# A change to a kernel

A Trainium2 kernel in raw Bass. Each change is traced through the code before it is run; then its result is given, and at the end why.

## The inputs

From the reference program:

~~~python
D_MODEL = 1024
BATCH = 1
SEQ = 1024
DEPTH = 2
DEC_BATCH = 1
DEC_SEQ = 64
PAST_LEN = 2048
CHUNK = 64
N_EVEN = (DEPTH + 1) // 2
N_ODD = DEPTH // 2
HEAD_DIM = 64
Q_BLOCK = 128
LN_EPS = 1e-5
ALPHA = (2 * DEPTH) ** 0.25
BETA = (8 * DEPTH) ** -0.25
D_FF = 4 * D_MODEL
A_HEADS = 8
A_KV_HEADS = 2
A_GROUP = A_HEADS // A_KV_HEADS
WINDOW = 128
WIN_CHUNKS = WINDOW // CHUNK
B_HEADS = 8
B_WIDTH = B_HEADS * HEAD_DIM
W_LORA = 64
A_LORA = 64
G_LORA = 128
B_COLS = 3 * B_WIDTH + W_LORA + A_LORA + G_LORA
RWKV_GN_EPS = 64e-5
C_HEADS = 4
C_VDIM = 2 * HEAD_DIM
C_WIDTH = C_HEADS * C_VDIM
D_HEADS = 8
D_KV_HEADS = 2
D_GROUP = D_HEADS // D_KV_HEADS
IDX_HEADS = 8
IDX_DIM = 64
TOPK_MAX = 256
EVEN_SPLIT = [A_HEADS * HEAD_DIM, A_KV_HEADS * HEAD_DIM, A_KV_HEADS * HEAD_DIM, B_COLS]
COLS_E = sum(EVEN_SPLIT)
COLS_O = sum(ODD_SPLIT)
D_MIX_E = A_HEADS * HEAD_DIM + B_WIDTH
D_MIX_O = C_WIDTH + D_HEADS * HEAD_DIM
kernel_name = 'chunk_streaming_hybrid_encoder_step'
~~~

The reference program's inputs, by name, type and shape:

~~~text
x_prompt: float32 [1, 1024, 1024]
x_sample: float32 [1, 64, 1024]
cache_a_k: float32 [1, 1, 128, 2, 64]
cache_a_v: float32 [1, 1, 128, 2, 64]
state_b_shift: float32 [1, 1, 1, 1792]
state_b_wkv: float32 [1, 1, 8, 64, 64]
cache_c_k: float32 [1, 1, 2048, 4, 2, 64]
cache_c_v: float32 [1, 1, 2048, 4, 128]
cache_d_k: float32 [1, 1, 2048, 2, 64]
cache_d_v: float32 [1, 1, 2048, 2, 64]
cache_d_kidx: float32 [1, 1, 2048, 64]
w_in_even: float32 [1, 1024, 2560]
sink_a: float32 [1, 8]
mu_b: float32 [1, 1792]
w0_b: float32 [1, 512]
w_up_b: float32 [1, 64, 512]
a0_b: float32 [1, 512]
a_up_b: float32 [1, 64, 512]
g_up_b: float32 [1, 128, 512]
k_k_b: float32 [1, 512]
k_a_b: float32 [1, 512]
r_k_b: float32 [1, 8, 64]
lnx_g_b: float32 [1, 512]
lnx_b_b: float32 [1, 512]
w_out_even: float32 [1, 1024, 1024]
w_in_odd: float32 [1, 1024, 2888]
lam_q1_c: float32 [1, 64]
lam_k1_c: float32 [1, 64]
lam_q2_c: float32 [1, 64]
lam_k2_c: float32 [1, 64]
subln_g_c: float32 [1, 128]
w_out_odd: float32 [1, 1024, 1024]
ln_mix_g: float32 [2, 1024]
ln_mix_b: float32 [2, 1024]
ln_ffn_g: float32 [2, 1024]
ln_ffn_b: float32 [2, 1024]
w_ff_up: float32 [2, 1024, 4096]
w_ff_down: float32 [2, 4096, 1024]
~~~

## The kernel

This version passes the check below. Parts that the changes do not touch are left out, as marked.

~~~python
import math
import numpy as np
import concourse.bass as bass
from concourse import mybir
F32 = mybir.dt.float32
F32R = mybir.dt.float32r
F16 = mybir.dt.float16
BF16 = mybir.dt.bfloat16
ALU = mybir.AluOpType
ACT = mybir.ActivationFunctionType
AX = mybir.AxisListType
D = 1024
KD = D // 128
TP = 1024
TS = 64
TE = TP + TS
NB = 3
TB = -(-TE // (2 * NB)) * 2
T = NB * TB
# ... lines 20 to 43 left out
CONST = {}
# ... lines 45 to 49 left out
    CONST[_n] = (_at, _c)
    _at += _c
NCONST = _at
# ... lines 53 to 87 left out
class Steps:
    def __init__(self, nc, name, steps):
        self.sem, self.steps, self.at = nc.alloc_semaphore(name), list(steps), 0
# ... lines 91 to 98 left out
def ds(start, n):
    return bass.ds(start, n) if not isinstance(start, int) else slice(start, start + n)
# ... lines 101 to 111 left out
def bank(m, b):
    return m.ps[:, b * 512:(b + 1) * 512]
def linear_out(m, buf):
    return m.ps[:, buf * 2048:(buf + 1) * 2048].rearrange("p (b t) -> p b t", b=4)[:, 0:NB, 0:TB]
def heads4(ap):
    return ap.rearrange("p (h c) -> p h c", h=4)
SLOTS = 4
# ... lines 119 to 124 stand in the diff
        m.rounded[key] = m.nc.alloc_sbuf_tensor_at(f"rounded_{ap.offset}_{size}", [128, over + size], F32R,
                                                   offset=m.arena_at + 4 * (ap.offset - over))
    whole = m.rounded[key][:, over:over + size]
    return whole if len(ap.shape) == 2 else whole.rearrange("p (k c) -> p k c", k=ap.shape[1])
class Ring:
    def __init__(self, m):
        nc, self.m = m.nc, m
        self.loaded = [nc.alloc_semaphore(f"weights_loaded{s}") for s in range(SLOTS)]
# ... lines 133 to 136 left out
        self.x_high, self.x_split = nc.alloc_semaphore("operand_high"), nc.alloc_semaphore("operand_split")
        self.next = (0, [0] * SLOTS, 0, 0)
    def begin(self, at, ndma, pieces, tiles):
        self.pieces, self.loads, self.operands, self.tiles = self.next
        self.ndma = ndma
        self.next = (self.pieces + pieces,
                     [n + len(range(s, pieces, SLOTS)) * ndma * 16 for s, n in enumerate(self.loads)],
                     self.operands + 8, self.tiles + tiles)
        arena = self.m.arena
        self.low = arena[:, at:at + SLOTS * 1024].rearrange("p (s k c) -> p s k c", s=SLOTS, k=8)
        self.high = arena[:, at + SLOTS * 1024:at + RING].rearrange("p (s k c) -> p s k c", s=HIGHS, k=8)
        return self
    def load(self, sp, at, u, first, pairs):
        if not first or u >= SLOTS:
            sp.wait_ge(self.used, at + (self.pieces + u + 1 - SLOTS))
        for dst, src in pairs(self.low[:, u % SLOTS]):
            sp.dma_start(dst, src).then_inc(self.loaded[u % SLOTS], 16)
    def split(self, dve, at, fills, u, first):
        nc, m = self.m.nc, self.m
        low, high = self.low[:, u % SLOTS], self.high[:, u % HIGHS]
        dve.wait_ge(self.loaded[u % SLOTS], fills * 16 * self.ndma + (self.loads[u % SLOTS] + (u // SLOTS + 1) * 16 * self.ndma))
        if not first or u >= HIGHS:
            dve.wait_ge(self.used, at + (self.pieces + u + 1 - HIGHS))
        nc.vector.tensor_copy(rounded(m, high), low).then_inc(self.weights_high, 1)
        dve.wait_ge(self.weights_high, at + (self.pieces + u + 1))
        nc.vector.tensor_tensor(rounded(m, low), low, rounded(m, high), ALU.subtract).then_inc(self.weights_split, 1)
    def multiply(self, pe, at, u, x_high, x_low, ready=None):
        nc, m = self.m.nc, self.m
        pe.wait_ge(self.weights_split, at + (self.pieces + u + 1))
        low, high = self.low[:, u % SLOTS], self.high[:, u % HIGHS]
# ... lines 167 to 177 left out
def linear(m, name, tiles, loads, ndma, parts, operand, evacuate, on_vector=False, then=None, norm=None):
# ... lines 179 to 181 left out
    ring = m.linears.begin(m.ring, ndma, tiles, tiles)
    high = m.high.rearrange("p (k t) -> p k t", k=8)
    with nc.Block() as block:
        @block.sync
        def _(sp):
            def fill(i, first):
                for u in range(per):
                    ring.load(sp, i * per, u, first, lambda slot: loads(i, u, slot))
            repeat(sp, parts, fill)
        @block.gpsimd
        def _(pool):
            if on_vector:
                for u in range(tiles):
                    sum_square(m, u)
        @block.tensor
        def _(pe):
            if norm:
                norm.tensor(pe)
            def multiply(i, first):
                for u in range(per):
                    if norm and first and u == 1:
                        norm.scales_read(pe)
                    if not first or u >= 2:
                        pe.wait_ge(ring.freed, i * per + (ring.tiles + u - 1))
                    ready = (lambda k: pe.wait_ge(ring.x_split, ring.operands + k + 1)) if first and u == 0 else None
                    ring.multiply(pe, i * per, u, lambda k: high[:, k, :], operand, ready)
            repeat(pe, [(0, 1), (1, rounds)], multiply)
        def leave(engine, i, u):
            engine.wait_ge(ring.used, i * per + (ring.pieces + u + 1))
            evacuate(engine, i * per + u, linear_out(m, u % 2)).then_inc(ring.freed, 1)
            if then:
                engine.wait_ge(ring.freed, i * per + (ring.tiles + u + 1))
                then(i * per + u)
        @block.scalar
        def _(act):
            if norm:
                norm.scalar(act, ring, high)
            else:
                for k in range(8):
                    nc.scalar.activation(rounded(m, high[:, k, :]), operand(k), ACT.Copy).then_inc(ring.x_high, 1)
            if on_vector:
                for u in range(tiles):
                    act.wait_ge(ring.freed, ring.tiles + u + 1)
                    square_tile(m, m.x[:, u, :], u)
            else:
                repeat(act, [(0, 1), (1, rounds)], lambda i, first: [leave(act, i, u) for u in range(per)])
        @block.vector
        def _(dve):
            if norm:
                norm.vector(dve, ring, high, lambda: ring.split(dve, 0, 0, 0, True))
            def body(i, first):
                for u in range(per):
                    if not (norm and first and u == 0):
                        ring.split(dve, i * per, i, u, first)
                    if first and u == 0 and not norm:
                        for k in range(8):
                            dve.wait_ge(ring.x_high, ring.operands + k + 1)
                            nc.vector.tensor_tensor(rounded(m, operand(k)), operand(k), rounded(m, high[:, k, :]),
                                                    ALU.subtract)\
                                .then_inc(ring.x_split, 1)
# ... lines 242 to 249 left out
def sum_tile(m, tile, u):
# ... lines 251 to 253 left out
    else:
        nc.vector.wait_ge(m.tile_summed, m.tiles_summed)
        nc.vector.tensor_tensor(m.sum, m.sum, tile, ALU.add).then_inc(m.tile_summed, 1)
# ... lines 257 to 262 left out
def sum_square(m, u):
# ... lines 264 to 267 left out
    else:
        nc.gpsimd.wait_ge(m.square_summed, m.squares + u)
        nc.gpsimd.tensor_tensor(m.square_sum, m.square_sum, m.squares_of[:, u % 2, :], ALU.add)\
            .then_inc(m.square_summed, 1)
def place_sums(m, tiles):
# ... lines 273 to 281 stand in the diff
def halves(slot, src):
    return [(slot[:, 0:4], src[:, 0:4]), (slot[:, 4:8], src[:, 4:8])]
def grouped_columns(slot, w, base, a):
# ... lines 285 to 297 stand in the diff
    lastc = m.arena[:, at + 2 * T + 28:at + 2 * T + 56]
    lastr = m.arena[:, at + 2 * T + 64:at + 2 * T + 192]
    assert at + 2 * T + 192 <= m.limit - 8 * T
    shifts = 14
# ... lines 302 to 318 stand in the diff
                    .then_inc(stored, 16)
            sp.wait_ge(stored, 32)
        @block.tensor
        def _(pe):
# ... lines 323 to 337 stand in the diff
                    .then_inc(ring.freed, 1)
        @block.vector
        def _(dve):
            def shift(j):
                x, d = p[:, EVEN_TILES[j], :], diff[:, j % 2]
                dve.wait_ge(ring.freed, ring.tiles + j + 1)
                nc.vector.tensor_copy(lastc[:, j:j + 1], x[:, TP - 1:TP])
                nc.vector.tensor_copy(lastc[:, 14 + j:15 + j], x[:, TE - 1:TE])
                nc.vector.tensor_scalar(edge[:, j, 0:1], x[:, 0:1], -1.0, None, ALU.mult)
                nc.vector.tensor_tensor(edge[:, j, 1:2], m.col(ROWS["shift"] + j), x[:, TP:TP + 1], ALU.subtract)\
                    .then_inc(*S.step(f"edge{j}"))
                nc.vector.tensor_tensor(d[:, 1:T], x[:, 0:T - 1], x[:, 1:T], ALU.subtract).then_inc(*S.step(f"diff{j}"))
                dve.wait_ge(S.sem, S.done(0, f"diff{j}"))
                nc.vector.tensor_copy(d[:, 0:T:TP], edge[:, j, :]).then_inc(*S.step(f"first{j}"))
                dve.wait_ge(S.sem, S.done(0, f"first{j}"))
# ... lines 353 to 364 stand in the diff
            nc.vector.tensor_copy(lastr[0:28, :], bank(m, 3)[0:28, 0:128]).then_inc(last_moved, 1)
def tile_of(p, tile):
    if isinstance(tile, int):
        return p[:, tile, :]
    return p[:, ds(tile, 1), :].rearrange("p a t -> p (a t)")
ODD_TILES = ([("idx", 2816, 17)] + [("ck", 512 + 128 * a, 4 + a) for a in range(4)] + [("dk", 2048, 16)]
# ... lines 371 to 373 left out
ODD_TURNED = [u for u, (name, _, _) in enumerate(ODD_TILES) if name in ("idx", "ck", "dk", "cv", "dv")]
def project_odd(m, norm):
    nc, io = m.nc, m.io
    w = weight_view(io["w_in_odd"][0])
    rest = m.arena[:, m.after_x + 18 * T:m.after_x + 18 * T + 9 * 640 + 72]
# ... lines 379 to 382 left out
    tiles = len(ODD_TILES)
    ring = m.linears.begin(m.ring, 2, tiles, tiles)
    high = m.high.rearrange("p (k t) -> p k t", k=8)
    norm.dest = p[:, 8:16, :]
    kept, values_stored = nc.alloc_semaphore("x1_kept"), nc.alloc_semaphore("values_stored")
    stored = [nc.alloc_semaphore(f"rows_stored{i}") for i in range(2)]
    turned, rows = nc.alloc_semaphore("rows_turned_pe"), nc.alloc_semaphore("rows_moved")
# ... lines 390 to 392 left out
    groups = [(0, 4), (4, 8), (8, 9)]
    staged = [p[:, 14 + i, 0:512].rearrange("p (t c) -> p t c", t=4) for i in range(2)]
    def loads(u, slot):
        name, at, _ = ODD_TILES[u]
        if name == "idx":
            return [(slot[:, :, 0:72], w[:, :, at:at + 72]), (slot[:, :, 72:128], w[:, :, 0:56])]
        if name == "dq":
            return grouped_columns(slot, w, 1536, at // 64)
        return halves(slot, w[:, :, at:at + 128])
# ... lines 402 to 409 left out
    with nc.Block() as block:
        @block.sync
        def _(sp):
# ... lines 413 to 434 left out
            for u in range(tiles):
                ring.load(sp, 0, u, True, lambda slot: loads(u, slot))
                if u == 3:
                    sp.wait_ge(ring.x_high, ring.operands + 8)
                    sp.dma_start(io["x_kept"], p[:, 8:16, :].rearrange("p k t -> p (k t)")).then_inc(kept, 16)
# ... lines 440 to 442 left out
                if v == keys[0]:
                    sp.wait_ge(turned, group_at(v, 2) + 1)
# ... lines 445 to 450 left out
            for i in range(2):
                sp.wait_ge(stored[i], 16 * len(keys) * len(groups) // 2)
            sp.wait_ge(values_stored, 16 * 4)
        @block.tensor
        def _(pe):
            norm.tensor(pe)
            def turn(u, g):
# ... lines 458 to 461 left out
                pe.wait_ge(ring.freed, ring.tiles + u + 1)
                wide = 72 if name == "idx" else 128
                a, z = groups[g]
                for t in range(a, z):
                    tokens = slice(t * 128, min(t * 128 + 128, TE))
                    last = nc.tensor.transpose(bank(m, 3 + 4 * (n % 2))[0:tokens.stop - tokens.start,
                                                                        (t - a) * 128:(t - a) * 128 + wide],
                                               p[0:wide, tile, tokens], m.c("ident")[0:wide, 0:wide])
                last.then_inc(turned, 1)
            for u in range(tiles):
                if u == 1:
                    norm.scales_read(pe)
                if u >= 2:
                    pe.wait_ge(ring.freed, ring.tiles + u - 1)
                def ready(k):
                    if u == 0:
                        pe.wait_ge(ring.x_split, ring.operands + k + 1)
# ... lines 479 to 482 left out
        def _(act):
# ... lines 484 to 486 left out
            for u in range(tiles):
                name, _, tile = ODD_TILES[u]
                if name == "cv" and tile == 8:
                    act.wait_ge(kept, 16)
                if name == "iq":
                    act.wait_ge(turned, group_at(ODD_TURNED[-1], 2) + 1)
                    for i in range(2):
                        act.wait_ge(stored[i], 16 * len(keys) * len(groups) // 2)
                act.wait_ge(ring.used, ring.pieces + u + 1)
                nc.scalar.activation(blocks(p[:, tile, :]), linear_out(m, u % 2), ACT.Copy).then_inc(ring.freed, 1)
# ... lines 497 to 542 left out
def project_out(m, name, w, mixed, grouped):
# ... lines 544 to 546 left out
    def loads(i, u, slot):
        cols = ds(i * 512 + 128 * u, 128)
        return [(slot[0:64, grouped:grouped + 4], by_group[0][:, :, cols]),
                (slot[64:128, grouped:grouped + 4], by_group[1][:, :, cols]),
                (slot[:, plain:plain + 4], rows[:, plain:plain + 4, cols])]
    place_sums(m, m.p[:, 8 + grouped:12 + grouped, :])
    linear(m, name, 8, loads, 3, [(0, 1), (1, 2)], mixed, add_residual(m), on_vector=True,
           then=lambda tile: sum_tile(m, m.x[:, tile, :], tile))
def mlp(m, layer, norm):
# ... lines 556 to 560 left out
    m.acc, high, hidden, hidden_high = (m.arena[:, w + n * 8 * T:w + (n + 1) * 8 * T]
                                        .rearrange("p (k t) -> p k t", k=8) for n in range(4))
    assert w + 32 * T + RING <= m.limit
    ring = m.linears.begin(w + 32 * T, 2, 64, 0)
# ... lines 565 to 569 left out
    with nc.Block() as block:
        @block.sync
        def _(sp):
            def fill(q, first):
                for u in range(8):
                    ring.load(sp, q * 16, u, first,
                              lambda slot: halves(slot, up[:, :, ds(q * D + 128 * u, 128)]))
                for u in range(8):
                    ring.load(sp, q * 16, 8 + u, first,
                              lambda slot: halves(slot, down[:, ds(q * 8, 8), 128 * u:128 * u + 128]))
            repeat(sp, quarters, fill)
        @block.gpsimd
        def _(pool):
            for u in range(8):
                sum_square(m, u)
        @block.tensor
        def _(pe):
            norm.tensor(pe)
            def multiply(q, first):
                for u in range(8):
# ... lines 590 to 595 left out
                    ready = (lambda k: pe.wait_ge(ring.x_split, ring.operands + k + 1)) if first and u == 0 else None
                    ring.multiply(pe, q * 16, u, lambda k: high[:, k, :], lambda k: m.x[:, k, :], ready)
                for u in range(8):
# ... lines 599 to 602 left out
                    ready = (lambda k: pe.wait_ge(hidden_split, q * 8 + (had + k + 1))) if u == 0 else None
# ... lines 604 to 620 left out
        def _(dve):
            def split_hidden(q, u):
                dve.wait_ge(squared, q * 8 + (had + u + 1))
                nc.vector.tensor_copy(rounded(m, hidden_high[:, u, :]), hidden[:, u, :]).then_inc(hidden_rounded, 1)
                dve.wait_ge(hidden_rounded, q * 8 + (had + u + 1))
                nc.vector.tensor_tensor(rounded(m, hidden[:, u, :]), hidden[:, u, :],
                                        rounded(m, hidden_high[:, u, :]),
                                        ALU.subtract).then_inc(hidden_split, 1)
            def add(q, u):
                dve.wait_ge(ring.used, q * 16 + (ring.pieces + 9 + u))
                acc = blocks(m.acc[:, u, :])
                if isinstance(q, int) and q == 0:
                    nc.vector.scalar_tensor_tensor(out=acc, in0=acc, scalar=ALPHA, in1=linear_out(m, u % 2),
                                                   op0=ALU.mult, op1=ALU.add).then_inc(added, 1)
                else:
                    nc.vector.tensor_tensor(acc, acc, linear_out(m, u % 2), ALU.add).then_inc(added, 1)
# ... lines 637 to 652 left out
class Norm:
    def __init__(self, m, name, gain, shift, source=None, split=True):
        nc = m.nc
        self.m, self.gain, self.shift, self.split = m, gain, shift, split
# ... lines 657 to 688 left out
    def scalar(self, act, ring=None, high=None):
# ... lines 690 to 696 left out
        for k in range(8):
# ... lines 698 to 700 left out
            if self.split:
                act.wait_ge(self.G.sem, self.G.done(0, f"g{k}"))
                nc.scalar.activation(rounded(m, high[:, k, :]), self.dest[:, k, :], ACT.Copy).then_inc(ring.x_high, 1)
    def vector(self, dve, ring=None, high=None, early=None):
# ... lines 705 to 712 left out
        def low(k):
            dve.wait_ge(ring.x_high, ring.operands + k + 1)
            tt(rounded(m, m.x[:, k, :]), self.dest[:, k, :], rounded(m, high[:, k, :]), ALU.subtract)\
                .then_inc(ring.x_split, 1)
# ... lines 717 to 720 left out
        tt(self.small[:, 1, :], self.sums[:, 1, 0:9], self.small[:, 0, :], ALU.subtract).then_inc(*self.V.step("var"))
# ... lines 722 to 728 left out
        nc.vector.scalar_tensor_tensor(out=self.diag, in0=m.c("ident").unsqueeze(1).to_broadcast([128, 9, 128]),
# ... lines 730 to 737 left out
        for k in range(8):
            normal(k)
            if self.split and k >= 2:
                low(k - 2)
# ... lines 742 to 769 stand in the diff
            n = 0
            for name, src, count in by_rows:
                act.dma_start(rows[ROWS[name]:ROWS[name] + count, :],
                              src[0].rearrange("(k p) -> k p", p=128)).then_inc(params, 16)
# ... lines 774 to 779 left out
                act.dma_start(rows[ROWS[name]:ROWS[name] + 16, :],
                              io[src].rearrange("l (k p) -> (l k) p", p=128)).then_inc(params, 16)
            act.dma_start(m.sink, io["sink_a"].partition_broadcast(128).rearrange("p a h -> p (a h)"))\
               .then_inc(sinks, 16)
# ... lines 784 to 811 stand in the diff
                    at = (t % 2) * 1024 + k * 128
                    last = nc.tensor.transpose(m.ps[:, at:at + n], natural[0:n, t, k * 128:(k + 1) * 128],
                                               m.c("ident")[0:n, 0:n])
                last.then_inc(turned, 1)
            pe.wait_ge(params, 16 * 14)
            nc.tensor.transpose(bank(m, 4)[:, 0:128], rows, m.c("ident")).then_inc(turned, 1)
def window_attention(m):
    nc, io = m.nc, m.io
    w = m.work
# ... lines 821 to 830 left out
    top, low, total, sink_e, inv = (st[:, 8 * n:8 * n + 8] for n in range(5))
# ... lines 832 to 836 left out
    with nc.Block() as block:
# ... lines 838 to 853 left out
        def _(pool):
            nc.gpsimd.memset(qz, 0.0)
            join(m, pool, m.joined)
        @block.tensor
        def _(pe):
            def turn(bk, src, n, name):
                nc.tensor.transpose(bank(m, bk)[0:n, 0:128], src, m.c("ident")).then_inc(*pre.step(name))
            for t in range(9):
                n = 128 if t < 8 else TS
                if t >= 4:
                    pe.wait_ge(prev.sem, prev.done(0, f"v{t - 4}"))
                turn(t % 4, vT[:, t * 128:t * 128 + n], n, f"v{t}")
            pe.wait_ge(cached, 32)
            turn(4, kcache, 128, "kc")
            turn(5, kT[:, TP - 128:TP], 128, "k7")
            turn(6, kT[:, TP:TE], TS, "k8")
        @block.vector
        def _(dve):
            for t in range(9):
                n = 128 if t < 8 else TS
                dve.wait_ge(pre.sem, pre.done(0, f"v{t}"))
                nc.vector.tensor_copy(vn[0:n, t, :], bank(m, t % 4)[0:n, 0:128]).then_inc(*prev.step(f"v{t}"))
            for name, bk, dst in (("kc", 4, kct), ("k7", 5, out_rows[:, 0, :]), ("k8", 6, out_rows[0:64, 1, :])):
                dve.wait_ge(pre.sem, pre.done(0, name))
                n = dst.shape[0]
                nc.vector.tensor_copy(dst, bank(m, bk)[0:n, 0:128]).then_inc(*prev.step(name))
    names = ("a_scores", "a_probs_turned", "a_out", "a_rows_turned", "a_q", "a_probs_moved", "a_rows_moved")
    PS, PT, PO, PU, AQ, AM, AU = (Steps(nc, n, [n]) for n in names)
    VP = Steps(nc, "a_logits", [f"logits{h}" for h in range(4)] + ["max", "top", "low"])
    VN = Steps(nc, "a_norm", ["sum", "inv", "norm"])
    AE = Steps(nc, "a_exps", [f"exp{h}" for h in range(4)] + ["sink"])
    kept = nc.alloc_semaphore("x_kept")
# ... lines 886 to 893 left out
    def tiles(t):
        return (1,) if kind(t) == "first" else (0, 1)
    def rows_of(t, j):
        return TS if kind(t) == "sample" and j == 1 else 128
# ... lines 898 to 904 stand in the diff
            with engine.Fori(1, NQ - 1) as t:
                body(t, t + 1)
            body(NQ - 1, NQ)
            body(NQ, None)
# ... lines 909 to 911 left out
        def _(act):
            def take_wait(t, place):
                if not isinstance(t, int):
                    idle = m.om[:, 5 + place:6 + place]
                    nc.scalar.activation(idle, idle, ACT.Copy)
            def load(t, g):
                n = TS if kind(t) == "sample" else 128
                if waits(t):
                    ended(act, PS, t * 2 + (g - 2))
                take_wait(t, g)
                half = slice(64 * g, 64 * g + 64)
                nc.scalar.activation(qz[half, 4 * g:4 * g + 4, 0:n], q[half, :, ds(t * 128, n)], ACT.Copy,
                                     scale=SCALE).then_inc(*one(AQ))
            def exponentials(t, g):
                a, z = keys(t)
                act.wait_ge(VP.sem, VP.done(t * 2 + g, "low"))
# ... lines 928 to 971 left out
        def _(dve):
            def prepare(t, g):
# ... lines 974 to 989 left out
                nc.vector.tensor_scalar(low[:, mine], low[:, mine], -1.0, None, ALU.mult).then_inc(*VP.step("low"))
# ... lines 991 to 1077 left out
def rwkv_prepare(m):
    nc, io = m.nc, m.io
# ... lines 1080 to 1089 left out
    sg, cum, before, tmp = (m.arena[:, w + n * T:w + n * T + T] for n in range(4))
# ... lines 1091 to 1101 left out
    om = m.om
# ... lines 1103 to 1105 left out
    with nc.Block() as block:
        @block.sync
        def _(sp):
            sp.dma_start(wa_up[0:64], io["w_up_b"][0]).then_inc(loaded, 16)
            sp.dma_start(wa_up[64:128], io["a_up_b"][0]).then_inc(loaded, 16)
            sp.dma_start(m.g_up, io["g_up_b"][0]).then_inc(loaded, 16)
        @block.tensor
        def _(pe):
            pe.wait_ge(loaded, 48)
            for h in range(4):
                cols = slice(128 * h, 128 * h + 128)
# ... lines 1117 to 1198 left out
def rwkv_chunks(m):
    nc, io = m.nc, m.io
# ... lines 1201 to 1203 left out
    slot = {n: m.arena[:, m.x_at + i * 256:m.x_at + (i + 1) * 256] for i, n in enumerate(names)}
# ... lines 1205 to 1249 left out
    def multiply(steps, name, t, *terms):
        out = psum(name, t)
        for h in range(4):
            for i, (lhsT, rhs) in enumerate(terms):
                for o in (0, 64):
                    last = nc.tensor.matmul(out[o:o + 64, h, :], tile(lhsT, t)[o:o + 64, h, :],
                                            tile(rhs, t)[o:o + 64, h, :], start=(i == 0), stop=(i == len(terms) - 1))
        last.then_inc(*steps.step(name))
# ... lines 1258 to 1276 left out
    def tensor(pe):
# ... lines 1278 to 1298 left out
        for t in range(NCHUNK + 1):
            following = t < NCHUNK
            for i, n in enumerate(LEVELS):
# ... lines 1302 to 1308 left out
                turned, passed = beside[n]
# ... lines 1310 to 1392 left out
    def scalar(act):
        def turned(name, t):
# ... lines 1395 to 1414 left out
        def _(pool):
            nc.gpsimd.memset(slot["S"], 0.0).then_inc(cleared, 1)
        @block.vector
        def _(dve):
            dve.wait_ge(cleared, 1)
            vector(dve)
        @block.scalar
        def _(act):
            scalar(act)
# ... lines 1424 to 1445 left out
        def _(sp):
            for h in range(8):
                o = 64 * (h % 2)
                sp.dma_start(heads4(slot["state_in"])[o:o + 64, h // 2, :], io["state_b_wkv"][0, 0, h])\
                  .then_inc(st_load, 16)
            for n in range(2):
                sp.wait_ge(st_move, 2 * n + 1)
                for h in range(8):
                    o = 64 * (h % 2)
                    sp.dma_start(heads_out[n][h], heads4(slot["state_out"])[o:o + 64, h // 2, :])\
                      .then_inc(stored, 16)
            sp.wait_ge(stored, 32 * 8)
# ... lines 1458 to 1472 left out
        def _(sp):
            sp.dma_start(m.arena[:, m.x_at:m.x_at + 8 * T], m.io["x_kept"]).then_inc(back, 16)
            sp.wait_ge(back, 16)
# ... lines 1476 to 1550 left out
def odd_attention(m):
    nc, io = m.nc, m.io
# ... lines 1553 to 1587 left out
    low, inv, best, lam_rows = small[:, 0:2], small[:, 8:16], small[:, 16:24], small[:, 24:25]
# ... lines 1589 to 1603 left out
    turned, moved = nc.alloc_semaphore("probs_turned"), nc.alloc_semaphore("probs_moved")
# ... lines 1605 to 1608 left out
    index_q, index_made, index_relu, index_read = (
        nc.alloc_semaphore(f"index_{n}") for n in ("queries", "made", "relu", "read"))
# ... lines 1611 to 1613 left out
    ready = nc.alloc_semaphore("o_ready")
# ... lines 1615 to 1619 left out
        def _(pool):
            for a in (q.rearrange("p h q -> p (h q)"), q_s, qi.rearrange("p h q -> p (h q)"),
                      qi_s.rearrange("p b q -> p (b q)"), on_d):
                nc.gpsimd.memset(a, 0.0)
        @block.sync
        def _(sp):
            c = io["consts"]
            sp.dma_start(probs[:, 0:TP], c[:, CONST["distP"][0]:CONST["distP"][0] + TP]).then_inc(dist_loaded, 16)
            sp.dma_start(both, c[:, CONST["both"][0]:CONST["both"][0] + 128]).then_inc(dist_loaded, 16)
            sp.dma_start(on[:, 0, 0:128], c[:, CONST["corner"][0]:CONST["corner"][0] + 128]).then_inc(dist_loaded, 16)
            sp.wait_ge(free, 1)
            sp.dma_start(probs, c[:, CONST["distS"][0]:CONST["distS"][0] + LS]).then_inc(dist_loaded, 16)
# ... lines 1632 to 1635 left out
            nc.vector.tensor_copy(ident16, m.c("ident"))
# ... lines 1637 to 1651 left out
        t.qt, t.sample = qt, qt == NQ
        t.n = TS if t.sample else 128
        t.cols = slice(qt * 128, qt * 128 + t.n)
# ... lines 1655 to 1657 left out
    def queries(qt, kind):
# ... lines 1659 to 1661 left out
        tiles = -(-t.nk // 128)
        cuts = list(range(0, tiles - 1 if t.sample else tiles, 3 if t.sample else 4)) + [tiles]
        t.groups = list(zip(cuts, cuts[1:]))
        t.penal = kind == "D" and t.nk > TOPK
        t.qtile = 0 if kind == "C" else 8
        t.load = t.sample and kind == "C"
# ... lines 1668 to 1672 left out
        t.turned = count_on("turned", 4 * t.per)
# ... lines 1674 to 1741 left out
        at, width = (0, 128) if t.sample else (h * 128, 128) if t.kind == "C" else (h * 64, 64)
# ... lines 1743 to 1753 left out
    def unit_tensor(pe, t, i, h, after):
        r = i + t.round
        pe.wait_ge(t.f.E[h].sem, t.f.E[h].done(r, "exp"))
        groups = groups_of(t, h)
# ... lines 1758 to 1800 left out
        act.wait_ge(t.f.V[h].sem, t.f.V[h].done(r, "low"))
# ... lines 1802 to 1998 left out
    with nc.Block() as block:
# ... lines 2000 to 2021 left out
        def _(act):
            for before, run in runs:
# ... lines 2024 to 2036 left out
                def body(t, i, after):
                    for h in t.f.units:
                        if after:
                            load_queries(act, *after, h)
                        groups = groups_of(t, h)
# ... lines 2042 to 2081 left out
        def _(sp):
# ... lines 2083 to 2111 left out
            sp.dma_start(second, io["x_kept"]).then_inc(x_back, 16)
            sp.wait_ge(x_back, 16)
def diff_finish(m):
# ... lines 2115 to 2120 left out
    ready = nc.alloc_semaphore("f_ready")
    with nc.Block() as block:
        @block.tensor
        def _(pe):
            pe.wait_ge(ready, 1)
            for h in range(4):
                pe.wait_ge(A.sem, A.done(h, "sq"))
                for b in range(NB):
                    last = nc.tensor.matmul(m.ps[:, b * 512:b * 512 + TB], ones, sq[:, b * TB:(b + 1) * TB],
                                            start=True, stop=True)
                last.then_inc(*P.step("sum"))
        @block.scalar
        def _(act):
            for h in range(4):
                nc.scalar.activation(sq, m.p[:, h, :], ACT.Square).then_inc(*A.step("sq"))
                act.wait_ge(P.sem, P.done(h, "sum"))
                if h:
                    act.wait_ge(V.sem, V.done(h - 1, "normal"))
                nc.scalar.activation(blocks(rstd), linear_out(m, 0), ACT.Sqrt, bias=m.eps(0)).then_inc(*A.step("std"))
        @block.vector
        def _(dve):
            nc.vector.memset(ones, 1.0 / 128)
            nc.vector.tensor_scalar(gain[:, 0:1], m.col(ROWS["subln"]), 1.0 - LAM_INIT, None, ALU.mult)\
                .then_inc(ready, 1)
            dve.wait_ge(ready, 1)
            for h in range(4):
                dve.wait_ge(A.sem, A.done(h, "std"))
                nc.vector.reciprocal(rstd, rstd).then_inc(*V.step("rstd"))
                dve.wait_ge(V.sem, V.done(h, "rstd"))
                nc.vector.scalar_tensor_tensor(out=m.p[:, h, :], in0=m.p[:, h, :], scalar=gain[:, 0:1], in1=rstd,
                                               op0=ALU.mult, op1=ALU.mult).then_inc(*V.step("normal"))
def store(m, norm):
    nc, io = m.nc, m.io
    rows = m.arena[:, m.work:m.work + 2 * D].rearrange("p (s d) -> p s d", s=2)
    turned, moved = nc.alloc_semaphore("y_turned"), nc.alloc_semaphore("y_moved")
    stored = [nc.alloc_semaphore(f"y_stored{s}") for s in range(2)]
    with nc.Block() as block:
        @block.scalar
        def _(act):
            norm.scalar(act)
        @block.tensor
        def _(pe):
# ... lines 2163 to 2165 left out
            for t in range(9):
                n = 128 if t < 8 else TS
                if t >= 2:
                    pe.wait_ge(moved, t - 1)
                for k in range(8):
                    at = (t % 2) * 1024 + k * 128
                    last = nc.tensor.transpose(m.ps[0:n, at:at + 128], m.x[:, k, t * 128:t * 128 + n], m.c("ident"))
                last.then_inc(turned, 1)
        @block.vector
        def _(dve):
            norm.vector(dve)
            for t in range(9):
                n = 128 if t < 8 else TS
                dve.wait_ge(turned, t + 1)
                if t >= 2:
                    dve.wait_ge(stored[t % 2], 16 * (t // 2))
                nc.vector.tensor_copy(rows[0:n, t % 2, :], m.ps[0:n, (t % 2) * 1024:(t % 2) * 1024 + 1024])\
                    .then_inc(moved, 1)
        @block.sync
        def _(sp):
            for t in range(9):
                sp.wait_ge(moved, t + 1)
                out = io["y_prompt"][0, t * 128:t * 128 + 128] if t < 8 else io["y_sample"][0]
                sp.dma_start(out, rows[0:128 if t < 8 else TS, t % 2, :]).then_inc(stored[t % 2], 16)
            sp.wait_ge(stored[0], 16 * 5)
            sp.wait_ge(stored[1], 16 * 4)
def build(nc, io):
    io["x_kept"] = nc.dram_tensor("x_kept", (128, KD * T), F32, kind="Internal").ap()
    m = Core()
    m.nc, m.io = nc, io
    columns = 53200
    m.arena_at = (nc.sbuf_base + 31) // 32 * 32
    m.arena = nc.alloc_sbuf_tensor("arena", [128, columns], F32)
    m.rounded = {}
    m.ps = nc.alloc_psum_tensor("psum", [128, 4096], F32)
    at = [0]
# ... lines 2202 to 2204 left out
    m.nconst = CONST["distP"][0]
    m.const = room(m.nconst)
    m.cols = room(128)
# ... lines 2208 to 2210 left out
    m.om = room(8)
    m.c = lambda name: m.const[:, CONST[name][0]:CONST[name][0] + CONST[name][1]]
    m.eps = lambda n: m.c("eps")[:, n:n + 1]
    m.col = lambda n: m.cols[:, n:n + 1]
    m.linears = Ring(m)
    m.joined = nc.alloc_semaphore("x_joined")
    m.tile_summed, m.tiles_summed = nc.alloc_semaphore("tile_summed"), 0
    m.tile_squared, m.square_summed, m.squares = (nc.alloc_semaphore("tile_squared"),
                                                  nc.alloc_semaphore("square_summed"), -8)
    m.mlp_sems = [nc.alloc_semaphore(f"mlp_{n}")
                  for n in ("relu", "added", "squared", "hidden_high", "hidden_split")]
    room(-at[0] % 8)
    m.x_at = at[0]
    m.x = room(KD * T).rearrange("p (k t) -> p k t", k=KD)
# ... lines 2225 to 2236 stand in the diff
    rwkv_prepare(m)
    rwkv_chunks(m)
    rwkv_finish(m)
    m.ring = m.work
    project_out(m, "out0", io["w_out_even"][0], lambda k: m.p[:, k, :], 0)
    m.work = after_x
    mlp(m, 0, Norm(m, "ln0", ROWS["mixg"], ROWS["mixb"]))
    norm = Norm(m, "ln1", ROWS["ffng"], ROWS["ffnb"], m.acc)
    m.p = m.arena[:, after_x:after_x + 18 * T].rearrange("p (k t) -> p k t", k=18)
    m.work = after_x + 18 * T + (9 * 640 + 72)
    m.ring = m.odd_work = m.work
    assert m.ring + RING <= columns - 8 * T
# ... lines 2249 to 2251 left out
    m.ring = m.work
    project_out(m, "out1", io["w_out_odd"][0], lambda k: m.p[:, k if k < 4 else 4 + k, :], 4)
    m.work = after_x
# ... lines 2255 to 2269 left out
def kernel(**inputs):
# ... lines 2271 to 2273 left out
    arrays, io = {}, {}
    for name in _INS:
        a = np.ascontiguousarray(inputs[name])
        arrays[f"in_{name}"] = a
        io[name] = nc.dram_tensor(f"in_{name}", a.shape, F32, kind="ExternalInput").ap()
    arrays["in_consts"] = constants()
    io["consts"] = nc.dram_tensor("in_consts", (128, NCONST), F32, kind="ExternalInput").ap()
    for name, shape in _OUTS:
        io[name] = nc.dram_tensor(f"out_{name}", shape, F32, kind="ExternalOutput").ap()
# ... lines 2283 to 2285 left out
~~~

## The check

Each version is built for the chip and then run in the instruction-level simulator with its race detector on. The run must end, and the outputs must be finite and agree with the reference within bounds. A version can fail by a data race, a semaphore race, a deadlock, NaN or inf, wrong values, a read of memory that it has not written, or a refusal by the build. The simulator fills memory that was never written with NaN and refuses most reads of bytes that still belong to an earlier tile.

## Change 1, to the kernel above

~~~diff
--- before.py
+++ after.py
@@ -119,6 +119,8 @@
 HIGHS = 2
 RING = (SLOTS + HIGHS) * 1024
 def rounded(m, ap):
+    if ap.dtype == F32R:
+        return ap
     size, over = math.prod(ap.shape[1:]), (m.arena_at // 4 + ap.offset) % 8
     key = (ap.offset, size)
     if key not in m.rounded:
@@ -273,9 +275,11 @@
     m.squares += 8
     m.sum, m.square_sum, m.squares_of = tiles[:, 0, :], tiles[:, 1, :], tiles[:, 2:4, :]
 def join(m, pool, joined):
-    high = m.high.rearrange("p (k t) -> p k t", k=8)
+    high, low = rounded(m, m.high.rearrange("p (k t) -> p k t", k=8)), rounded(m, m.x)
+    whole = m.nc.alloc_sbuf_tensor_at("x_joined", [128, 8 * T], F32, offset=m.arena_at + 4 * m.x_at)
+    m.x_whole = whole[:, :]
     for k in range(8):
-        m.nc.gpsimd.tensor_tensor(m.x[:, k, :], rounded(m, m.x[:, k, :]), rounded(m, high[:, k, :]), ALU.add)\
+        m.nc.gpsimd.tensor_tensor(whole[:, k * T:k * T + T], low[:, k, :], high[:, k, :], ALU.add)\
             .then_inc(joined, 1)
 def weight_view(w):
     return w.rearrange("(k p) c -> p k c", p=128)
@@ -285,13 +289,18 @@
     return [(slot[:, :, 64 * g:64 * g + 64], w[:, :, base + 256 * g + 64 * a:base + 256 * g + 64 * a + 64])
             for g in range(2)]
 EVEN_TILES = list(range(4, 16)) + [18, 19, 16, 17, 0, 1, 2, 3]
-def project_even(m):
+def even_loads(m, u, slot):
+    w = weight_view(m.io["w_in_even"][0])
+    tile = EVEN_TILES[u]
+    if tile < 4:
+        return grouped_columns(slot, w, 0, tile)
+    at = {16: 512, 17: 640, 18: 2304, 19: 2432}.get(tile, 256 + 128 * tile)
+    return halves(slot, w[:, :, at:at + 128])
+def project_even(m, ring):
     nc, io = m.nc, m.io
-    w = weight_view(io["w_in_even"][0])
     p = m.p
     tiles = len(EVEN_TILES)
-    ring = m.linears.begin(m.ring, 2, tiles, tiles)
-    high = m.high.rearrange("p (k t) -> p k t", k=8)
+    high, low = rounded(m, m.high.rearrange("p (k t) -> p k t", k=8)), rounded(m, m.x)
     at = m.ring + RING
     diff = m.arena[:, at:at + 2 * T].rearrange("p (s t) -> p s t", s=2)
     edge = m.arena[:, at + 2 * T:at + 2 * T + 28].rearrange("p (k e) -> p k e", e=2)
@@ -302,17 +311,12 @@
     S = Steps(nc, "b_shift_dve", sum([[f"edge{j}", f"diff{j}", f"first{j}", f"mixed{j}"] for j in range(shifts)], []))
     last_turned, last_moved = nc.alloc_semaphore("b_last_turned"), nc.alloc_semaphore("b_last_moved")
     stored = nc.alloc_semaphore("b_shift_stored")
-    def loads(u, slot):
-        tile = EVEN_TILES[u]
-        if tile < 4:
-            return grouped_columns(slot, w, 0, tile)
-        at = {16: 512, 17: 640, 18: 2304, 19: 2432}.get(tile, 256 + 128 * tile)
-        return halves(slot, w[:, :, at:at + 128])
     with nc.Block() as block:
         @block.sync
         def _(sp):
-            for u in range(tiles):
-                ring.load(sp, 0, u, True, lambda slot: loads(u, slot))
+            for u in range(SLOTS, tiles):
+                ring.load(sp, 0, u, True, lambda slot: even_loads(m, u, slot))
+            sp.wait_ge(m.consts_loaded, 16)
             sp.wait_ge(last_moved, 1)
             for n, out in enumerate(("b_shift_p", "b_shift_s")):
                 sp.dma_start(io[out][0, 0, 0].rearrange("(k p) -> k p", p=128), lastr[14 * n:14 * n + 14, :])\
@@ -323,15 +327,14 @@
             for u in range(tiles):
                 if u >= 2:
                     pe.wait_ge(ring.freed, ring.tiles + u - 1)
-                ready = (lambda k: pe.wait_ge(ring.x_split, ring.operands + k + 1)) if u == 0 else None
-                ring.multiply(pe, 0, u, lambda k: high[:, k, :], lambda k: m.x[:, k, :], ready)
+                if u == 0:
+                    pe.wait_ge(ring.x_split, ring.operands + 8)
+                ring.multiply(pe, 0, u, lambda k: high[:, k, :], lambda k: low[:, k, :])
                 if u == shifts + 2:
                     pe.wait_ge(S.sem, S.done(0, f"edge{shifts - 1}"))
                     nc.tensor.transpose(bank(m, 3)[0:28, 0:128], lastc, m.c("ident")).then_inc(last_turned, 1)
         @block.scalar
         def _(act):
-            for k in range(8):
-                nc.scalar.activation(rounded(m, high[:, k, :]), m.x[:, k, :], ACT.Copy).then_inc(ring.x_high, 1)
             for u in range(tiles):
                 act.wait_ge(ring.used, ring.pieces + u + 1)
                 nc.scalar.activation(blocks(p[:, EVEN_TILES[u], :]), linear_out(m, u % 2), ACT.Copy)\
@@ -353,12 +356,8 @@
                 nc.vector.scalar_tensor_tensor(out=x, in0=d, scalar=m.col(ROWS["mu"] + j), in1=x,
                                                op0=ALU.mult, op1=ALU.add).then_inc(*S.step(f"mixed{j}"))
             for u in range(tiles):
-                ring.split(dve, 0, 0, u, True)
-                if u == 0:
-                    for k in range(8):
-                        dve.wait_ge(ring.x_high, ring.operands + k + 1)
-                        nc.vector.tensor_tensor(rounded(m, m.x[:, k, :]), m.x[:, k, :], rounded(m, high[:, k, :]),
-                                                ALU.subtract).then_inc(ring.x_split, 1)
+                if u:
+                    ring.split(dve, 0, 0, u, True)
                 if 0 <= u - 2 < shifts:
                     shift(u - 2)
             dve.wait_ge(last_turned, 1)
@@ -742,28 +741,39 @@
         if self.split:
             low(6)
             low(7)
-def start(m):
+def start(m, ring):
     nc, io = m.nc, m.io
+    high = rounded(m, m.high.rearrange("p (k t) -> p k t", k=8))
+    low = rounded(m, m.x)
     natural = m.arena[:, m.work:m.work + 9 * D].rearrange("p (t d) -> p t d", t=9)
     rows = m.arena[:, m.work + 9 * D:m.work + 9 * D + 128]
-    consts = nc.alloc_semaphore("consts_loaded")
+    consts = m.consts_loaded = nc.alloc_semaphore("consts_loaded")
     params = nc.alloc_semaphore("params_loaded")
-    prompt = nc.alloc_semaphore("prompt_loaded")
-    sample = nc.alloc_semaphore("sample_loaded")
+    groups = [range(0, 1), range(1, 3), range(3, 6), range(6, 9)]
+    tokens = [nc.alloc_semaphore(f"tokens_loaded{g}") for g in range(len(groups))]
+    padded = nc.alloc_semaphore("tokens_padded")
     sinks = m.sinks_loaded = nc.alloc_semaphore("sinks_loaded")
     cleared = nc.alloc_semaphore("rows_cleared")
     turned = nc.alloc_semaphore("turned")
     moved = nc.alloc_semaphore("turned_moved")
+    raised = nc.alloc_semaphore("tokens_high")
     by_rows = [("mu", io["mu_b"], 14), ("w0", io["w0_b"], 4), ("a0", io["a0_b"], 4), ("kk", io["k_k_b"], 4),
                ("ka", io["k_a_b"], 4), ("lnxg", io["lnx_g_b"], 4), ("lnxb", io["lnx_b_b"], 4),
                ("subln", io["subln_g_c"], 1)]
     with nc.Block() as block:
         @block.sync
         def _(sp):
-            sp.dma_start(m.const, io["consts"][:, 0:m.nconst]).then_inc(consts, 16)
-            sp.dma_start(natural[:, 0:8, :], io["x_prompt"][0].rearrange("(t p) d -> p t d", p=128))\
-              .then_inc(prompt, 16)
-            sp.dma_start(natural[0:TS, 8, :], io["x_sample"][0]).then_inc(sample, 16)
+            assert CONST["ident"][0] == 0
+            sp.dma_start(m.const[:, 0:128], io["consts"][:, 0:128]).then_inc(tokens[0], 16)
+            for g, held in enumerate(groups):
+                for t in held:
+                    if t < 8:
+                        sp.dma_start(natural[:, t, :], io["x_prompt"][0, t * 128:t * 128 + 128])\
+                          .then_inc(tokens[g], 16)
+            sp.dma_start(natural[0:TS, 8, :], io["x_sample"][0]).then_inc(tokens[3], 16)
+            for u in range(SLOTS):
+                ring.load(sp, 0, u, True, lambda slot: even_loads(m, u, slot))
+            sp.dma_start(m.const[:, 128:], io["consts"][:, 128:m.nconst]).then_inc(consts, 16)
         @block.scalar
         def _(act):
             act.wait_ge(cleared, 1)
@@ -784,28 +794,42 @@
             for v, name in enumerate(("lam_q1_c", "lam_k1_c", "lam_q2_c", "lam_k2_c")):
                 act.dma_start(m.lam_in[:, v, :], io[name].partition_broadcast(128).rearrange("p a h -> p (a h)"))\
                    .then_inc(sinks, 16)
+            for t in range(9):
+                n = 128 if t < 8 else TS + T - TE
+                act.wait_ge(turned, t + 1)
+                nc.scalar.activation(high[:, :, t * 128:t * 128 + n],
+                                     m.ps[:, (t % 2) * 1024:(t % 2) * 1024 + 1024]
+                                     .rearrange("p (k t) -> p k t", k=8)[:, :, 0:n], ACT.Copy).then_inc(raised, 1)
             act.wait_ge(sinks, 16 * 5)
+        @block.gpsimd
+        def _(pool):
+            nc.gpsimd.memset(natural[TS:TS + T - TE, 8, :], 0.0).then_inc(padded, 1)
         @block.vector
         def _(dve):
             nc.vector.memset(m.om, 0.0)
             nc.vector.memset(rows, 0.0).then_inc(cleared, 1)
-            nc.vector.memset(m.x[:, :, TE:T], 0.0)
             for t in range(9):
-                n = 128 if t < 8 else TS
-                dve.wait_ge(turned, t + 1)
-                nc.vector.tensor_copy(m.x[:, :, t * 128:t * 128 + n],
-                                      m.ps[:, (t % 2) * 1024:(t % 2) * 1024 + 1024]
-                                      .rearrange("p (k t) -> p k t", k=8)[:, :, 0:n]).then_inc(moved, 1)
+                n = 128 if t < 8 else TS + T - TE
+                cols = slice(t * 128, t * 128 + n)
+                dve.wait_ge(raised, t + 1)
+                nc.vector.tensor_tensor(low[:, :, cols], m.ps[:, (t % 2) * 1024:(t % 2) * 1024 + 1024]
+                                        .rearrange("p (k t) -> p k t", k=8)[:, :, 0:n], high[:, :, cols], ALU.subtract)\
+                    .then_inc(moved, 1)
+            dve.wait_ge(moved, 9)
+            nc.vector.memset(m.om[:, 6:7], 0.0).then_inc(ring.x_high, 8)
+            nc.vector.memset(m.om[:, 7:8], 0.0).then_inc(ring.x_split, 8)
+            ring.split(dve, 0, 0, 0, True)
             dve.wait_ge(turned, 10)
             nc.vector.tensor_copy(m.cols, bank(m, 4)[:, 0:128]).then_inc(moved, 1)
         @block.tensor
         def _(pe):
-            pe.wait_ge(consts, 16)
-            pe.wait_ge(prompt, 16)
             for t in range(9):
-                n = 128 if t < 8 else TS
+                n = 128 if t < 8 else TS + T - TE
+                for g, held in enumerate(groups):
+                    if t == held[0]:
+                        pe.wait_ge(tokens[g], 16 * max(2, len(held)))
                 if t == 8:
-                    pe.wait_ge(sample, 16)
+                    pe.wait_ge(padded, 1)
                 if t >= 2:
                     pe.wait_ge(moved, t - 1)
                 for k in range(8):
@@ -898,7 +922,7 @@
     with nc.Block() as block:
         @block.sync
         def _(sp):
-            sp.dma_start(io["x_kept"], m.arena[:, m.x_at:m.x_at + 8 * T]).then_inc(kept, 16)
+            sp.dma_start(io["x_kept"], m.x_whole).then_inc(kept, 16)
             sp.wait_ge(kept, 16)
         def rounds(engine, body):
             body(0, 1)
@@ -2225,12 +2249,13 @@
     after_x = m.after_x = at[0]
     m.limit = columns
     m.work = after_x
-    start(m)
     m.p = m.arena[:, after_x:after_x + 21 * T].rearrange("p (k t) -> p k t", k=21)
-    m.work = after_x + 21 * T
-    m.ring, m.high = m.work, m.arena[:, columns - 8 * T:columns]
+    m.ring, m.high = after_x + 21 * T, m.arena[:, columns - 8 * T:columns]
     assert m.ring + RING <= columns - 8 * T
-    project_even(m)
+    ring = m.linears.begin(m.ring, 2, len(EVEN_TILES), len(EVEN_TILES))
+    start(m, ring)
+    m.work = m.ring
+    project_even(m, ring)
     window_attention(m)
     m.state = m.arena[:, m.work:m.work + 512]
     m.work += 512
~~~

### Trace

1. Hunks in order.
 - `rounded`: returns an operand that is already F32R.
 - `join`: reads whole-tensor F32R views of `high` and `m.x`, and writes a new F32 tensor `x_joined` over `m.x_at`.
 - `even_loads`: moved out of `project_even`, whose weight loads now start at `SLOTS`. SP there waits for `consts_loaded`.
 - `project_even` PE waits once for `x_split`. The ACT and DVE operand split is gone, and so is weight split 0.
 - `start`: four `tokens` semaphores, `padded`, `raised`. Weights 0 to 3 are loaded early, ACT writes `high`, DVE writes `low`, and weight 0 is split.
 - `window_attention` stores `m.x_whole`.
 - `build`: `begin`, `m.ring` and `m.high` precede `start`.

2. Sizes. TE = 1088, TB = ceil(1088/6)*2 = 364, T = 1092, so T - TE = 4 and the last token tile has n = 68, columns 1024 to 1092. `m.high` starts at 53200 - 8736 = 44464, a multiple of 8. `m.arena_at` is a multiple of 32 bytes, so `over` is 0. `room(-at[0] % 8)` aligns `m.x_at` too. The whole views cover exactly 8736 columns, and the high one ends at the arena's end.

3. Does `start` overlap the early weights? `natural` and `rows` take 9216 + 128 = 9344 columns from `after_x`. The ring begins 21*1092 = 22932 columns after it, and its end is asserted to lie below `m.high`. No byte is shared. `project_even` writes `p` over `natural` only in a later block.

4. Token semaphores. `tokens[0]` gets ident and tile 0: 32, and the wait is 16*max(2,1) = 32. `tokens[1]` gets tiles 1, 2: 32 against 32. `tokens[2]` gets 3, 4, 5: 48 against 48. `tokens[3]` gets 6, 7 and the sample: 48 against 48. Each wait is for the full total, which the Trainium skill's DMA page requires before landed data may be assumed. The PE waits at t = 0, 1, 3, 6, each before the group's first transpose.

5. Tile 8 reads `natural[0:68, 8, ...]`. Are rows 64 to 67 written? The DMA fills 0 to 63. Pool does `memset(natural[TS:TS + T - TE, 8, :], 0.0).then_inc(padded, 1)`, on partitions 64 to 67 of SBUF, and PE waits `padded` at t = 8. This also replaces the removed memset of `m.x[:, :, TE:T]`: zeros give high 0 and low 0.

6. PSUM traffic. Tile t uses columns (t%2)*1024 onward: banks 0, 1 or 2, 3. ACT reads after `turned >= t+1`; DVE reads after `raised >= t+1`, so not beside ACT on the same bank. PE at t = 2 waits `moved >= 1`, which is DVE finished with tile 0, itself after ACT. At t = 5, `moved >= 4` releases tile 3; at t = 8, `moved >= 7` releases tile 6. While DVE reads tile 4 in banks 0, 1, ACT may read tile 5 in banks 2, 3 and PE cannot start tile 6 until `moved >= 5`. The params transpose writes bank 4. No collision.

7. Operand legality. ACT Copy takes PSUM F32 to SBUF F32R. DVE `tensor_tensor` has in0 in PSUM and in1 in SBUF; the Trainium skill's PSUM page allows at most one PSUM tensor input, so this is legal. Shapes are [128, 8, n] throughout. The arithmetic equals the old split: high is rounded x, low is x minus it.

8. Deadlock in `start`? ACT issues the printed parameter DMAs before its new loop; its only printed wait ahead of them is `cleared`, from DVE's second instruction. PE needs SP's DMAs and Pool's memset, both free of cross waits; SP's `ring.load` for u < 4 has no wait since `first` is true. The DVE weight split waits `loaded[0] >= 32`, from two DMAs of `halves`. PE's last wait, 16*14, comes from DMAs issued earlier. The chain advances.

9. Ring bookkeeping. `begin` runs once with 20 tiles, as before. EVEN_TILES has 12 + 4 + 4 = 20. Weights u = 0 to 3 are tiles 4 to 7, loaded in `start`; u = 4 waits `used >= 1`, u = 19 waits `used >= 16`. DVE splits u = 0 in `start` and 1 to 19 later, so `weights_split` still reaches 20. PE's u = 0 waits for 1.

10. Are `x_high` and `x_split` left at the counts the next user expects? Each gets one increment of 8 from a DVE memset after `dve.wait_ge(moved, 9)`. `operands` advances by 8 in `begin`, so both agree. An increment of 8 on a compute instruction: the Trainium skill states compute semaphores go up by 1, without showing a refusal of a larger step on such an instruction. This is the least certain build point. The later incrementer of `x_high`, ACT, comes blocks later. The memsets of `m.om[:, 6:7]` and `[:, 7:8]` write zeros over an earlier DVE zero, behind that wait on DVE's own increments.

11. Constants. Only columns 0 to 127 are awaited in `start`, with ident asserted at 0. `m.const[:, 128:]` is still in flight into `project_even`. Does anything there read it? The printed uses are `m.c("ident")` and `m.col`, and `m.cols` is a separate buffer that DVE writes in `start`. SP waits `m.consts_loaded` inside `project_even`, so the following blocks, where `m.eps` appears, start after arrival.

12. F32R names. `ring.multiply` gets `high[:, k, :]` and `low[:, k, :]`, already F32R; the new early return stops `rounded` wrapping them with a relative offset. Its middle lines are left out, but it calls on the same operands as before. Both tensors were written under these names in `start`. `join` asks for the same key (offset, 8736) and gets the same tensors.

13. `join` writes `whole[:, k*T:k*T+T]` in place over `low[:, k, :]`, same addresses, elementwise, on Pool in SBUF. `m.x_whole` is set while the first `window_attention` block is traced, and the later block's DMA of [128, 8736] matches `x_kept`. The tensor shares the string `x_joined` with a semaphore, a different kind of object; no printed line shows them in one namespace. `project_odd` keeps x from `p`, and no second call of `join` is printed.

14. Four more semaphores than before are allocated (six new, two removed); the total cannot be formed from the printed lines. Weighing: the riskiest new access is the DVE read of PSUM and `high` right behind ACT, closed by `dve.wait_ge(raised, t + 1)` with PE's reuse closed by `pe.wait_ge(moved, t - 1)`. What stays open is a builder objection to the increment of 8 or to the names. The forecast is a pass.

Verdict before the run: it passes the check (chance of passing: 82 in 100).

### Result

The version passed the check. It also gave the right result on a Trainium2 chip.

## Why change 1 passed

A near version read memory that it had not written, or went out of bounds:

~~~text
RuntimeError: Attempt to read data for sbuf tensor rounded_44464_1092_314 (id: 11) accessed memory that's potentially conflicting with
  - rounded_44464_8736_49 (line 125, 
~~~

From that version to this one (the hunks that bear on the fault; one other is left out):

~~~diff
--- before.py
+++ after.py
@@ -120,4 +120,6 @@
 RING = (SLOTS + HIGHS) * 1024
 def rounded(m, ap):
+    if ap.dtype == F32R:
+        return ap
     size, over = math.prod(ap.shape[1:]), (m.arena_at // 4 + ap.offset) % 8
     key = (ap.offset, size)
@@ -274,7 +276,9 @@
     m.sum, m.square_sum, m.squares_of = tiles[:, 0, :], tiles[:, 1, :], tiles[:, 2:4, :]
 def join(m, pool, joined):
-    high = m.high.rearrange("p (k t) -> p k t", k=8)
+    high, low = rounded(m, m.high.rearrange("p (k t) -> p k t", k=8)), rounded(m, m.x)
+    whole = m.nc.alloc_sbuf_tensor_at("x_joined", [128, 8 * T], F32, offset=m.arena_at + 4 * m.x_at)
+    m.x_whole = whole[:, :]
     for k in range(8):
-        m.nc.gpsimd.tensor_tensor(m.x[:, k, :], rounded(m, m.x[:, k, :]), rounded(m, high[:, k, :]), ALU.add)\
+        m.nc.gpsimd.tensor_tensor(whole[:, k * T:k * T + T], low[:, k, :], high[:, k, :], ALU.add)\
             .then_inc(joined, 1)
 def weight_view(w):
@@ -297,5 +301,5 @@
     p = m.p
     tiles = len(EVEN_TILES)
-    high = m.high.rearrange("p (k t) -> p k t", k=8)
+    high, low = rounded(m, m.high.rearrange("p (k t) -> p k t", k=8)), rounded(m, m.x)
     at = m.ring + RING
     diff = m.arena[:, at:at + 2 * T].rearrange("p (s t) -> p s t", s=2)
@@ -326,5 +330,5 @@
                 if u == 0:
                     pe.wait_ge(ring.x_split, ring.operands + 8)
-                ring.multiply(pe, 0, u, lambda k: high[:, k, :], lambda k: m.x[:, k, :])
+                ring.multiply(pe, 0, u, lambda k: high[:, k, :], lambda k: low[:, k, :])
                 if u == shifts + 2:
                     pe.wait_ge(S.sem, S.done(0, f"edge{shifts - 1}"))
@@ -792,5 +796,5 @@
                    .then_inc(sinks, 16)
             for t in range(9):
-                n = 128 if t < 8 else TS
+                n = 128 if t < 8 else TS + T - TE
                 act.wait_ge(turned, t + 1)
                 nc.scalar.activation(high[:, :, t * 128:t * 128 + n],
@@ -800,13 +804,11 @@
         @block.gpsimd
         def _(pool):
-            nc.gpsimd.memset(m.x[:, :, TE:T], 0.0)
-            nc.gpsimd.memset(m.high.rearrange("p (k t) -> p k t", k=8)[:, :, TE:T], 0.0).then_inc(padded, 1)
+            nc.gpsimd.memset(natural[TS:TS + T - TE, 8, :], 0.0).then_inc(padded, 1)
         @block.vector
         def _(dve):
             nc.vector.memset(m.om, 0.0)
             nc.vector.memset(rows, 0.0).then_inc(cleared, 1)
-            dve.wait_ge(padded, 1)
             for t in range(9):
-                n = 128 if t < 8 else TS
+                n = 128 if t < 8 else TS + T - TE
                 cols = slice(t * 128, t * 128 + n)
                 dve.wait_ge(raised, t + 1)
@@ -822,8 +825,10 @@
         def _(pe):
             for t in range(9):
-                n = 128 if t < 8 else TS
+                n = 128 if t < 8 else TS + T - TE
                 for g, held in enumerate(groups):
                     if t == held[0]:
                         pe.wait_ge(tokens[g], 16 * max(2, len(held)))
+                if t == 8:
+                    pe.wait_ge(padded, 1)
                 if t >= 2:
                     pe.wait_ge(moved, t - 1)
@@ -918,5 +923,5 @@
         @block.sync
         def _(sp):
-            sp.dma_start(io["x_kept"], m.arena[:, m.x_at:m.x_at + 8 * T]).then_inc(kept, 16)
+            sp.dma_start(io["x_kept"], m.x_whole).then_inc(kept, 16)
             sp.wait_ge(kept, 16)
         def rounds(engine, body):
~~~

The change could most easily break over names. `start` now writes the operand halves as whole F32R tensors of 8 * 1092 = 8736 columns, while `rounded` caches by `(ap.offset, size)`. A slice of the plain arena view, wrapped by itself, would become another tensor of 1092 columns over the same bytes.

The near version shows this. Its `project_even` took `high` as a plain view of `m.high`, and the message reports a read of `rounded_44464_1092_314` conflicting with `rounded_44464_8736_49`; 53200 - 8736 = 44464 is the start of `m.high`. The message does not name the instruction; the reader is likely the PE multiply, which comes before the reads in `join`.

Here `high, low = rounded(m, ...), rounded(m, m.x)` fetches the tensors that `start` wrote, and `if ap.dtype == F32R: return ap` keeps their slices under that name. `join` also reads slices of these tensors and writes `x_joined`, and the store reads `m.x_whole`, that same name. The pad columns 1088 to 1091 follow the rule too: zeros in `natural` pass through PE, so ACT and DVE write them under the F32R names.

The rule, that bytes be read under the name that wrote them, is inferred from the message; the cache key only explains why a second name arises.

The trace in hindsight. The forecast was right. Step 12 decided it: the early return and the shared key (offset, 8736) keep writer and reader on one tensor, and step 13 carries this to `m.x_whole`. Step 14 ranked the DVE read of PSUM as the riskiest access; the near run failed over names instead, a danger that step 12 had already closed. 

The result settles the doubts of steps 10, 13 and 14: the increments of 8 build, the string `x_joined` for both a tensor and a semaphore is accepted, and the semaphores suffice. Steps 8 and 12 rested partly on left-out lines: the other parameter DMAs and the middle of `multiply`.

To carry over. When a change makes one block write a buffer through a whole-tensor alias, check that each later read of those bytes, padding and stores included, resolves to the same alias and not to a per-slice one over the same addresses, until the bytes are written under another name; from then on the reads should go under that name, since the simulator refuses most reads under any other.
